# A change to a kernel

A Trainium2 kernel in raw Bass. Each change is traced through the code before it is run; then its result is given, and at the end why.

## The inputs

From the reference program:

~~~python
D_MODEL = 1024
BATCH = 1
SEQ = 256
DEPTH = 2
DEC_BATCH = 8
DEC_SEQ = 4
PAST_LEN = 2048
PAGE_SIZE = 128
MIX_WIDTH = D_MODEL
CONV_WIDTH = MIX_WIDTH // 2
CONV_K = 3
DN_HEADS = 4
DN_HEAD_DIM = (MIX_WIDTH - CONV_WIDTH) // DN_HEADS
DN_WIDTH = DN_HEADS * DN_HEAD_DIM
DN_CONV_K = 4
DN_CHUNK = 64
D_FF = 2816
N_EXPERTS = 8
TOP_K = 2
D_EXPERT = D_FF // 2
N_DENSE = (DEPTH + 1) // 2
N_MOE = DEPTH // 2
DEEPNORM_ALPHA = (2.0 * DEPTH) ** 0.25
DEEPNORM_BETA = (8.0 * DEPTH) ** -0.25
LN_EPS = 1e-5
RMS_EPS = 1e-6
OFF_CB = 0
OFF_CC = OFF_CB + CONV_WIDTH
OFF_CH = OFF_CC + CONV_WIDTH
OFF_QKV = OFF_CH + CONV_WIDTH
OFF_Z = OFF_QKV + 3 * DN_WIDTH
OFF_BETA = OFF_Z + DN_WIDTH
OFF_A = OFF_BETA + DN_HEADS
P_TOTAL = OFF_A + DN_HEADS
kernel_name = 'hymba_conv_gdn_deepnorm_adaln_step'
F32 = jnp.float32
_drawn_inputs = setup_inputs
def setup_inputs(seed: int = 0) -> dict:
    key = jax.random.key(seed)
    ks = jax.random.split(key, 32)
    nrm = jax.random.normal
    d = D_MODEL
    dt = jnp.exp(jax.random.uniform(ks[10], (DEPTH, DN_HEADS), F32, np.log(1e-3), np.log(1e-1)))
    return {
        'x_prompt': nrm(ks[0], (BATCH, SEQ, d), F32),
        'x_sample': nrm(ks[1], (DEC_BATCH, DEC_SEQ, d), F32),
        'state_conv': nrm(ks[2], (DEPTH, DEC_BATCH, CONV_K - 1, CONV_WIDTH), F32),
        'state_dn_conv': nrm(ks[3], (DEPTH, DEC_BATCH, DN_CONV_K - 1, 3 * DN_WIDTH), F32),
        'state_dn': 0.1 * nrm(ks[4], (DEPTH, DEC_BATCH, DN_HEADS, DN_HEAD_DIM, DN_HEAD_DIM), F32),
        'c_prompt': nrm(ks[5], (BATCH, d), F32),
        'c_sample': nrm(ks[6], (DEC_BATCH, d), F32),
        'w_in': nrm(ks[7], (DEPTH, d, P_TOTAL), F32) * d ** -0.5,
        'conv_w': nrm(ks[8], (DEPTH, CONV_K, CONV_WIDTH), F32) * CONV_K ** -0.5,
        'dn_conv_w': nrm(ks[9], (DEPTH, DN_CONV_K, 3 * DN_WIDTH), F32) * DN_CONV_K ** -0.5,
        'a_log': jnp.log(jax.random.uniform(ks[11], (DEPTH, DN_HEADS), F32, 1.0, 16.0)),
        'dt_bias': dt + jnp.log(-jnp.expm1(-dt)),
        'dn_norm_w': 1.0 + 0.02 * nrm(ks[12], (DEPTH, DN_HEAD_DIM), F32),
        'w_out': nrm(ks[13], (DEPTH, MIX_WIDTH, d), F32) * MIX_WIDTH ** -0.5 * DEEPNORM_BETA,
        'w_ada': nrm(ks[14], (DEPTH, d, 6 * d), F32) * d ** -0.5 * 0.2,
        'b_ada': 0.02 * nrm(ks[15], (DEPTH, 6 * d), F32),
        'ln_g': 1.0 + 0.02 * nrm(ks[16], (DEPTH, 2, d), F32),
        'ln_b': 0.02 * nrm(ks[17], (DEPTH, 2, d), F32),
        'w_ff_gate': nrm(ks[18], (N_DENSE, d, D_FF), F32) * d ** -0.5,
        'w_ff_up': nrm(ks[19], (N_DENSE, d, D_FF), F32) * d ** -0.5,
        'w_ff_down': nrm(ks[20], (N_DENSE, D_FF, d), F32) * D_FF ** -0.5 * DEEPNORM_BETA,
        'w_router': nrm(ks[21], (N_MOE, d, N_EXPERTS), F32) * d ** -0.5,
        'b_router': 0.01 * nrm(ks[22], (N_MOE, N_EXPERTS), F32),
        'w_exp_gate': nrm(ks[23], (N_MOE, N_EXPERTS, d, D_EXPERT), F32) * d ** -0.5,
        'w_exp_up': nrm(ks[24], (N_MOE, N_EXPERTS, d, D_EXPERT), F32) * d ** -0.5,
        'w_exp_down': nrm(ks[25], (N_MOE, N_EXPERTS, D_EXPERT, d), F32) * D_EXPERT ** -0.5 * DEEPNORM_BETA,
    }
def setup_inputs(seed=0):
    import zlib
    import numpy as np
    out = dict(_drawn_inputs(seed))
    spreads = {}
    factors = {'dn_norm_w': 7.359, 'b_router': 4.078}
    for name, (base, spread) in spreads.items():
        noise = np.random.default_rng([zlib.crc32(name.encode()), seed]).standard_normal(out[name].shape)
        drawn = base * np.exp(spread * noise) if base else spread * noise
        out[name] = jnp.asarray(drawn.astype(out[name].dtype))
    for name, factor in factors.items():
        out[name] = (out[name] * factor).astype(out[name].dtype)
    return out
~~~

## The kernel

This version passes the check below. Parts that the changes do not touch are left out, as marked.

~~~python
from contextlib import ExitStack
import concourse.bass as bass
from concourse import mybir
F32 = mybir.dt.float32
F32R = mybir.dt.float32r
ALU = mybir.AluOpType
ACT = mybir.ActivationFunctionType
AX_X = mybir.AxisListType.X
P = 128
D = 1024
KT = D // P
NP_ = 256
# ... lines 13 to 36 left out
NU = 9
DEC = 8
C1U = [1, 3, 5, 7, 8]
BLK = 2048
RAW = 6
SPLIT = 2
W_IN = [('k', 8), ('k', 9), ('q', 6), ('q', 7), ('v', 10), ('v', 11),
        ('z', 12), ('z', 13), ('c', 2), ('h', 4), ('c', 3), ('h', 5), ('b', 0), ('b', 1)]
ADA_CB = 6 * D // 512
# ... lines 46 to 52 stand in the diff
XDB = D // 256
XB = XUP + 2 * XDB
XRAW = 8
XSPLIT = 4
TT = 96
NTT = N // TT
# ... lines 59 to 63 left out
SPREAD = []
for _r in range(DENSE, NE):
    SLOT_OFF[_r] = sum(w_ for _, _, w_ in SLOTS)
    _rest = CAPS[_r] - P
    assert _rest <= P // 2
# ... lines 69 to 78 left out
NSLOT = sum(w_ for _, _, w_ in SLOTS)
TILES = {r: [i for i, t in enumerate(SLOTS) if t[0] == r] for r in range(DENSE, NE)}
# ... lines 81 to 103 left out
def columns(i, w_):
    step = 512 // SPREAD[i]
    return [(a, min(a + step, w_)) for a in range(0, w_, step)]
# ... lines 107 to 110 left out
    n_ = SLOTS[i][2]
# ... lines 112 to 119 left out
XG = x_blocks()
NX = len(XG)
XFIRST = [next(g for g, t in enumerate(XG) if t[0] == r) for r in range(NE)]
REST = [g for g, t in enumerate(XG) if t[0] >= DENSE and len(TILES[t[0]]) > 1]
# ... lines 124 to 130 left out
def steps_of():
# ... lines 132 to 136 left out
    def more_ada(n=1):
        for _ in range(n):
# ... lines 139 to 150 left out
    for l in range(DEPTH):
# ... lines 152 to 159 left out
        fill = [(m, t) for m in range(6, 14) for t in range(2)]
        def filler(n=1):
            for _ in range(n):
# ... lines 163 to 165 left out
        def solve(k, lev):
            s.append((k, l, lev, 'A'))
            s.append((k, l, lev, 'B'))
            if lev == 2:
                s.append((k, l, lev, 'C'))
        def one(*names):
            for name in names:
                s.append((name, l))
# ... lines 174 to 211 left out
        solve('X', 2)
        cv('v', 0)
        tile(l, 5, 0)
        solve('Y', 2)
        cv('v', 1)
        tile(l, 5, 1)
        solve('X', 4)
        one('gi')
        more_ada()
        solve('Y', 4)
# ... lines 222 to 225 left out
        solve('X', 8)
        one('qd')
        filler()
        solve('Y', 8)
        s.append(('st_out', l, 0))
        more_ada()
        solve('X', 16)
        s.append(('st_out', l, 1))
        filler()
        solve('Y', 16)
# ... lines 236 to 238 left out
        solve('X', 32)
        one('v8')
        filler()
        solve('Y', 32)
        more_ada()
        solve('X', 64)
        filler()
        solve('Y', 64)
# ... lines 247 to 289 left out
        if l == 0:
# ... lines 291 to 294 left out
            assert not ada
# ... lines 296 to 299 left out
    assert not ada and not last
# ... lines 301 to 306 left out
def banks_of(step):
    k = step[0]
    one = lambda *b: {x: 1 for x in b}
# ... lines 310 to 313 left out
    if k == 'ada':
        return one(4) if ada_ends(*step[1:]) else {}
# ... lines 316 to 321 left out
    if k in ('pt', 'wo'):
        return one(step[3])
# ... lines 324 to 332 left out
        return one(2, 3, 6)
    if k == 'tokv':
        return one(7, 2, 3)
    if k == 'att':
        return one(6, 7, 2)
    if k == 'kk':
# ... lines 339 to 346 stand in the diff
        return one(2, 3, 6)
    if k == 'c0':
        return one(7, 2, 3)
    if k == 'c1':
        return one(6, 3)
    if k == 'c2':
# ... lines 353 to 367 left out
        elif s[0] in ('pt', 'wo') and s[3] == 0:
# ... lines 369 to 403 left out
        LOADS += [('lo', _m + _b) for _b in range(FFN_BLOCKS)]
    for _b, _k in banks_of(_s).items():
        _f[_b] += _k
def slot_freed(slot):
    kind, v = LOADS[max(x for x in range(len(LOADS)) if x % RAW == slot)]
    if kind == 'lo':
# ... lines 410 to 415 stand in the diff
    return [(e, slice(64 * e, 64 * e + 32), slice(64 * e + 32, 64 * e + 64)) for e in range(2)]
def rep(ap, at, n):
    a = ap.unsqueeze(at)
    shape = list(a.shape)
    shape[at] = n
    return a.broadcast_to(shape)
def program(nc, ins, outs, steps=None):
    steps = STEPS if steps is None else steps
    with ExitStack() as ctx:
# ... lines 425 to 431 left out
        bank = [ctx.enter_context(nc.psum_tensor(f"bank{i}", [P, 512], F32)) for i in range(8)]
        full = [S(f"bank_full{i}") for i in range(8)]
        read = [S(f"bank_read{i}") for i in range(8)]
# ... lines 435 to 459 left out
        lev = {s: sb(f"lev{s}", [P, P]) for s in [1] + LEVELS}
# ... lines 461 to 466 left out
        par = sb("par", [P, 2, 2, NU])
# ... lines 468 to 474 left out
        base = nc.sbuf_base
        base = (base + 63) // 64 * 64
        limit = nc.sbuf_usable_end
        def at(name, off, shape, dt=F32):
            n = 1
            for x in shape[1:]:
                n *= x
            assert base + 4 * (off + n) <= limit, (name, base + 4 * (off + n) - limit)
            return nc.alloc_sbuf_tensor_at(name, shape, dt, offset=base + 4 * off)
        U = P * NU
# ... lines 485 to 489 left out
        T_O = o; o += U
        TT_O = o; o += U
        ATT_O = o; o += U
        KD_O = o; o += U
        VB_O = o; o += U
# ... lines 495 to 503 left out
        SD = at("SD", EXT_O, [P, NSEQ, H, P])
        QKV = at("QKV", QKV_O, [P, QT, N])
        M = nc.alloc_sbuf_tensor_at("M", [P, NU, P], F32, offset=uh_at)
        MT = nc.alloc_sbuf_tensor_at("MT", [P, NU, P], F32, offset=uh_at + 4 * U)
        V = at("V", QKV_O + 2 * U, [P, NU, P])
        OT = at("OT", QKV_O, [P, H, N])
# ... lines 510 to 518 stand in the diff
        NSC = at("NSC", QKV_O + 2 * U, [2 * 9, CT * P])
        ATT = at("ATT", ATT_O, [P, NU, P])
        RB = at("RB", ATT_O, [P, H, N])
        SIN = nc.alloc_sbuf_tensor_at("SIN", [3 * NSEQ, QT * P + CW], F32, offset=hi_at + 4 * BLK)
        SQQ = nc.alloc_sbuf_tensor_at("SQQ", [P, H, N], F32, offset=hi_at + 4 * BLK)
        KD = at("KD", KD_O, [P, NU, P])
        SQ = at("SQ", KD_O, [P, H, N])
        VB = at("VB", VB_O, [P, NU, P])
        GU = at("GU", VB_O, [P, NU, P])
# ... lines 528 to 536 left out
        X = nc.alloc_sbuf_tensor_at("X", [P, NU, P], F32, offset=hi_at)
        SQO = at("SQO", CB_O, [P, H, N])
        EG = at("EG", EG_O, [P, 5, P])
        CTM = nc.alloc_sbuf_tensor_at("CTM", [P, 2, N], F32, offset=hi_at + 4 * U)
        YTM = at("YTM", R_O, [P, CE])
        WIH = nc.alloc_sbuf_tensor_at("WIH", [P, KT, N], F32R, offset=uh_at)
        WIL = at("WIL", T_O, [P, KT, N], F32R)
# ... lines 544 to 552 left out
        XSQ = at("XSQ", TT_O, [P, KT, N])
        LNM = at("LNM", TT_O + KT * N, [P, N])
        LNR = at("LNR", TT_O + KT * N + N, [P, N])
        WTM = at("WTM", TT_O + KT * N + 2 * N, [P, 2, NS])
        UAB = at("UAB", TT_O + KT * N + 2 * N + 2 * NS, [P, 2, KT, 1 + NSEQ])
        XAB = at("XAB", TT_O + KT * N + 2 * N + 2 * NS + 2 * KT * (1 + NSEQ), [P, 2, KT])
# ... lines 559 to 565 left out
        def at_m(name, off, shape, dt=F32):
# ... lines 567 to 569 left out
            assert mask_at + 4 * (off + n) <= limit, (name, mask_at + 4 * (off + n) - limit)
# ... lines 571 to 633 left out
        def turned(r, ci):
# ... lines 635 to 637 left out
            for f in range(0, CHUNK[ci], 2):
                n_f = min(2, CHUNK[ci] - f)
                out.append((slice(4 * ci + f, 4 * ci + f + n_f), slice(0, w_),
                            bank[b0 + f // 2][:, 0:n_f * w_].rearrange("p (f w) -> p f w", f=n_f)))
            return out
        def x_lo(dve, g):
# ... lines 644 to 646 left out
            dve.tensor_tensor(lo_x[g % XRAW][:, 0:XG[g][2] * XG[g][3]], x_raw(g),
                              hi_x[g % XSPLIT][:, 0:XG[g][2] * XG[g][3]].bitcast(F32),
                              ALU.subtract).then_inc(S("x_lo_made"), 1)
        def walk(fn):
            fills = [0] * 8
            for i, s in enumerate(steps):
# ... lines 653 to 662 left out
        def _(sp):
# ... lines 664 to 676 left out
            def step(s, i, base):
# ... lines 678 to 752 left out
                elif k == 'moe':
                    wg, wu, wd = ins['w_exp_gate'], ins['w_exp_up'], ins['w_exp_down']
                    for g, (r, b, kk, w_) in enumerate(XG):
# ... lines 756 to 782 left out
            walk(step)
        @block.gpsimd
        def _(pool):
# ... lines 786 to 817 left out
            for s in [1] + LEVELS:
                v = lev[s][:, :].rearrange("p (b h j) -> p b h j", h=2, j=s)
# ... lines 820 to 844 left out
            for l in range(DEPTH):
                pool.wait_ge(S("vx_made"), l + 1)
                for q in range(2):
                    s4 = slice(4 * q, 4 * q + 4)
                    for h in range(H):
                        dec = EG[:, 4, h * NS:h * NS + NS].rearrange("p (s t) -> p s t", t=NT)[:, s4, NT - 1]
                        op = pool.tensor_tensor(SD[:, s4, h, :], SD[:, s4, h, :], rep(dec, 2, P), ALU.mult)
# ... lines 852 to 857 left out
        def _(pe):
            def fill(base, b, nth=1):
                if base[b] + nth - 1 > 0:
                    pe.wait_ge(read[b], base[b] + nth - 1)
# ... lines 862 to 873 left out
            def x_tiles(b, t, g, xh, xl, start=True, stop=True):
                _, _, kk, w_ = XG[g]
# ... lines 876 to 881 left out
            def slot_tiles(out, g, xh, xl, start, stop):
                _, _, kk, w_ = XG[g]
# ... lines 884 to 890 left out
            def rest_block(g):
# ... lines 892 to 921 left out
                for k in range(kk):
                    for q, (c0, c1) in enumerate(columns(i, w_)):
# ... lines 924 to 950 left out
            def step(s, i, base):
# ... lines 952 to 1090 left out
                elif k == 'sp':
                    pe.wait_ge(S("o_norm" if s[2] == 'o' else "norm_made"), l + 1 if s[2] == 'o' else 2 * l + 1 + (s[2] == 'q'))
                    src = RBO if s[2] == 'o' else RB
                    for h, b in enumerate((2, 3, 6, 7)):
# ... lines 1095 to 1097 left out
                elif k == 'gc':
                    pe.wait_ge(S("g_made"), l + 1)
                    fill(base, 2)
                    g = small[:, 64:64 + NU]
# ... lines 1102 to 1115 left out
                elif k == 'tokk' or k == 'tokv':
# ... lines 1117 to 1121 left out
                    for q, b in enumerate((2, 3, 6) if k == 'tokk' else (7, 2, 3)):
                        fill(base, b)
                        for x, u in enumerate([4 * q + y for y in range(4)] if q < 2 else [8]):
                            src = KV8[:, 0 if k == 'tokk' else 1, :] if u == DEC else \
# ... lines 1126 to 1128 left out
                elif k == 'att' or k == 'kk':
# ... lines 1130 to 1133 left out
                    for q, b in enumerate((6, 7, 2) if k == 'att' else (3, 6, 7)):
                        fill(base, b)
                        for x, u in enumerate([4 * q + y for y in range(4)] if q < 2 else [8]):
                            t0 = 0 if k == 'att' else H
                            if u == DEC:
                                wk, xq = KV8[:, 0, :], QKV[:, t0:t0 + H, NP_:N]
                            else:
                                cols = slice((u % 2) * P, (u % 2) * P + P)
                                wk, xq = QKV[:, H + u // 2, cols], QKV[:, t0 + u // 2, cols]
                            mm = pe.matmul(bank[b][:, x * P:x * P + P], wk, xq, start=True, stop=True)
                        mm.then_inc(full[b], 1)
                elif k == 'mt':
                    pe.wait_ge(S("m_made"), l + 1)
                    for q, b in enumerate((2, 3, 6)):
                        fill(base, b)
# ... lines 1149 to 1166 stand in the diff
                                               start=True, stop=True)
                                if x == len(us) - 1:
                                    mm.then_inc(full[GRP[s[3]][to]], 1)
                elif k == 'Y' and s[2] >= 32:
                    us = GRP[s[3]][2]
                    for to in ((0, 1) if s[2] == 32 else (0,)):
                        pe.wait_ge(read[GRP[s[3]][to]], base[GRP[s[3]][to]])
                    for to in ((0, 1) if s[2] == 32 else (1,)):
                        fill(base, GRP[s[3]][to])
                    for x, u in enumerate(us):
                        v = slice(x * s[2], x * s[2] + s[2])
                        for to, up, down in corners(s[2]):
                            b = GRP[s[3]][to if s[2] == 32 else 1]
                            if s[2] == 32:
                                pe.matmul(bank[b][down, v], TTm[down, u, down], X[down, u, up], start=True, stop=True)
                            mm = pe.matmul(bank[b][up, v], X[down, u, up], TTm[down, u, down], start=True, stop=True)
# ... lines 1183 to 1199 stand in the diff
                    fill(base, 2)
                    for h in range(H):
                        mm = pe.matmul(bank[2][:, h * P:h * P + P], R[:, h, :], TTm[:, 2 * h + 1, :], start=True, stop=True)
                    mm.then_inc(full[2], 1)
                    fill(base, 3)
                    pe.matmul(bank[3][:, 0:P], R[:, 4, :], TTm[:, DEC, :], start=True, stop=True).then_inc(full[3], 1)
                    fill(base, 6)
                    for h in range(H):
                        mm = pe.matmul(bank[6][:, h * P:h * P + P], TTm[:, 2 * h, :], VB[:, 2 * h, :], start=True, stop=True)
                    mm.then_inc(full[6], 1)
                elif k == 'c0':
# ... lines 1211 to 1223 left out
                    for x, m_ in enumerate((WM, QM)):
# ... lines 1225 to 1230 left out
                elif k == 'c1':
                    pe.wait_ge(read[2], base[2])
                    fill(base, 6)
                    for h in range(H):
                        pe.matmul(bank[6][:, h * P:h * P + P], TTm[:, 2 * h + 1, :], VB[:, 2 * h + 1, :], start=True, stop=False)
# ... lines 1236 to 1238 left out
                    pe.matmul(bank[3][:, 0:P], TTm[:, DEC, :], VB[:, DEC, :], start=True, stop=True).then_inc(full[3], 1)
                elif k == 'c2':
# ... lines 1241 to 1252 left out
                    pe.matmul(bank[3][:, 0:P], V[:, DEC, :], ATT[:, DEC, :], start=True, stop=False)
                    pe.matmul(bank[3][:, 0:P], WQ[:, 1, :], ident[:, :], start=False, stop=True).then_inc(full[3], 1)
                elif k == 'su':
# ... lines 1256 to 1259 left out
                    for h, b in enumerate((2, 3, 6, 7)):
                        pe.matmul(bank[b][:, :], KD[32 * h:32 * h + 32, DEC, :],
# ... lines 1262 to 1350 left out
                elif k == 'moe':
# ... lines 1352 to 1397 left out
                    for v, u in enumerate(UG_ORDER):
# ... lines 1399 to 1411 left out
                        for x, ut in enumerate((UTH, UTL)):
# ... lines 1413 to 1495 left out
                    def turn_rest(r, ci):
# ... lines 1497 to 1506 left out
                        for j, fs in enumerate(rest_tiles(i, ci)):
# ... lines 1508 to 1511 left out
                    def scatter(r, pair, banks):
                        for x, b in enumerate(banks):
# ... lines 1514 to 1519 left out
                        for i in TILES[r][1:]:
                            w_ = SLOTS[i][2]
                            for x, b in enumerate(banks):
                                d = 2 * pair + x
                                step = 512 // SPREAD[i]
                                q, c = d % 4 * P // step * w_, d // 4 * step + d * P % step
# ... lines 1526 to 1601 left out
                    for h in range(2):
                        pe.wait_ge(S("ysl_made"), halves_of(2 * (NE - DENSE) - 1 + h))
                        for c in range(3):
                            to = bank[Y_BANKS[c, h]][0:Y_ROWS[c], :]
                            v = slice(c * P, c * P + Y_ROWS[c])
# ... lines 1607 to 1609 left out
            walk(step)
        @block.scalar
        def _(act):
            def got(base, b, nth=1):
                act.wait_ge(full[b], base[b] + nth)
# ... lines 1615 to 1644 left out
            def step(s, i, base):
# ... lines 1646 to 1677 left out
                elif k == 'ba':
                    got(base, 7)
                    act.copy(pb[:, 0:N - NS], bank[7][:, 0:NP_])
                    act.copy(pb[:, NP_:NP_ + P].rearrange("p (h t) -> p h t", h=H), rep(bank[7][:, NP_:N], 1, H)).then_inc(read[7], 1)
# ... lines 1682 to 1760 left out
                elif k == 'tokk' or k == 'tokv':
# ... lines 1762 to 1764 left out
                    for q, b in enumerate((2, 3, 6) if k == 'tokk' else (7, 2, 3)):
                        got(base, b)
                        for x, u in enumerate([4 * q + y for y in range(4)] if q < 2 else [8]):
# ... lines 1768 to 1770 left out
                elif k == 'mt':
                    for q, b in enumerate((2, 3, 6)):
                        got(base, b)
                        us = slice(4 * q, 4 * q + 4) if q < 2 else slice(8, 9)
                        w_ = (us.stop - us.start) * P
                        act.copy(MT[:, us, :], bank[b][:, 0:w_]).then_inc(read[b], 1)
# ... lines 1777 to 1849 left out
                elif k == 'moe':
                    act.wait_ge(S("logits_made"), 1)
                    act.copy(pb[:, 0:N], bank[6][:, 0:N]).then_inc(S("logits_copied"), 1)
                    def ut_hi(x):
                        act.wait_ge(S("ut_full"), x + 1)
                        v = slice(x // NTT * 512, x // NTT * 512 + 512)
# ... lines 1856 to 1872 left out
                    for g in range(XFIRST[DENSE]):
# ... lines 1874 to 1896 left out
                        if r == DENSE - 1 and b == XUP + 1:
                            w_ = SLOTS[TILES[DENSE][0]][2]
                            v = slice(SLOTS[TILES[DENSE][0]][1], SLOTS[TILES[DENSE][0]][1] + w_)
                            act.activation(UGH[:, :, 0:w_], UG[:, :, v], ACT.Copy).then_inc(S("ugh_made"), 1)
                    for g in range(XFIRST[DENSE], NX):
# ... lines 1902 to 1911 left out
                        if len(TILES[r]) > 1 and b in (4, 8, 12):
# ... lines 1913 to 1915 left out
                            for j, fs in enumerate(rest_tiles(i, ci)):
# ... lines 1917 to 1945 left out
                        if b == 13 and r + 1 < NE:
                            act.wait_ge(S("x_mm"), XFIRST[r] + SUP)
                            w_ = SLOTS[TILES[r + 1][0]][2]
                            v = slice(SLOTS[TILES[r + 1][0]][1], SLOTS[TILES[r + 1][0]][1] + w_)
# ... lines 1950 to 1956 left out
                        elif b in (16, 17):
                            h = b - 16
                            act.wait_ge(S("x_mm"), g + 1)
                            for t, i in enumerate(TILES[r]):
# ... lines 1961 to 1975 left out
            walk(step)
# ... lines 1977 to 1979 left out
        def _(dve):
# ... lines 1981 to 1986 left out
            def got(base, b, nth=1):
                dve.wait_ge(full[b], base[b] + nth)
# ... lines 1989 to 1991 left out
            def add_scaled(src, d, l, g, tmp):
# ... lines 1993 to 1995 left out
                then(dve.tensor_tensor(tmp.rearrange("p (s t) -> p s t", s=NSEQ),
                                       src[:, NP_:N].rearrange("p (s t) -> p s t", s=NSEQ),
                                       rep(gate[:, 1:], 2, NT), ALU.mult))
                return dve.tensor_tensor(xT[:, d, NP_:N], tmp, xT[:, d, NP_:N], ALU.add)
            def make_u(U, fac, add, q):
                d = slice(2 * q, 2 * q + 2)
                v = U[:, d, NP_:N].rearrange("p k (s t) -> p k s t", s=NSEQ)
                xs = xT[:, d, NP_:N].rearrange("p k (s t) -> p k s t", s=NSEQ)
                dve.tensor_tensor(v, xs, rep(fac[:, d, 1:], 3, NT), ALU.mult).then_inc(S("u_scaled"), 1)
                count_u[0] += 1
                for d_ in (2 * q, 2 * q + 1):
                    dve.tensor_scalar(U[:, d_, 0:NP_], xT[:, d_, 0:NP_], fac[:, d_, 0:1], add[:, d_, 0:1],
                                      ALU.mult, ALU.add)
                dve.wait_ge(S("u_scaled"), count_u[0])
                dve.tensor_tensor(v, v, rep(add[:, d, 1:], 3, NT), ALU.add).then_inc(S("u_made"), 1)
            def u_low(l, q):
                dve.wait_ge(S("uh_made"), QTR * l + q + 1)
                v = slice(2 * q, 2 * q + 2)
                dve.tensor_tensor(UL[:, v, :], U32[:, v, :], UH[:, v, :].bitcast(F32), ALU.subtract).then_inc(S("u_split"), 1)
            def w_low(l, d, x):
                dve.wait_ge(S("w_hi"), KT * l + W_HI.index(d) + 1)
                dve.tensor_tensor(WIL[:, d, :], x, WIH[:, d, :].bitcast(F32), ALU.subtract).then_inc(S("w_split"), 1)
            def low(n, m, r, b):
# ... lines 2019 to 2021 left out
                dve.tensor_tensor(lo[s_][:, 0:cols], raw[:, (n + b) % RAW, 0:cols],
                                  hi[s_][:, 0:cols].bitcast(F32), ALU.subtract).then_inc(S("lo_made"), 1)
# ... lines 2024 to 2028 left out
            def step(s, i, base):
# ... lines 2030 to 2032 left out
                w = lambda j, n_=NU: small[:, j:j + n_]
# ... lines 2034 to 2037 left out
                elif k == 'params':
# ... lines 2039 to 2047 left out
                    then(dve.tensor_tensor(PTM[:, :, :], p4, rep(hm[:, :], 1, 4), ALU.mult))
# ... lines 2049 to 2054 left out
                elif k == 'adaT':
                    c = s[2]
                    got(base, 5)
                    for x in range(2 if paired(l, c) else 4):
# ... lines 2059 to 2064 left out
                        bias = rep(pT[:, 0, l * 48 + d0:l * 48 + d0 + 4], 2, 9)
# ... lines 2066 to 2081 left out
                elif k == 'ba2':
# ... lines 2083 to 2089 left out
                    then(dve.tensor_tensor(t8, tk[:, 2, :, :], rep(hm[:, :], 1, 2), ALU.mult))
# ... lines 2091 to 2094 left out
                elif k == 'gb':
# ... lines 2096 to 2101 left out
                    dve.tensor_tensor(GU[:, 0:8, :], rep(tri[:, :], 1, 8), rep(small[:, 64:72], 2, P), ALU.mult)
                    dve.tensor_scalar(GU[:, 8, :], tri4[:, :], small[:, 72:73], None, ALU.mult).then_inc(S("g_made"), 1)
                elif k in ('pt', 'wo'):
# ... lines 2105 to 2116 left out
                    else:
                        what, blk_ = W_IN[s[2]]
                        if what == 'h':
                            j = (blk_ - 4) * 2 + t
                            got(base, b)
                            for x, (dst, sl) in enumerate(zip(halves(CH[:, j, :], CK - 1), (slice(0, NP_), slice(NP_, N)))):
# ... lines 2123 to 2170 left out
                elif k == 'norm':
                    q0 = 0 if s[2] == 'q' else H
                    for h, b in enumerate((2, 3, 6, 7)):
# ... lines 2174 to 2185 left out
                elif k == 'gs':
# ... lines 2187 to 2189 left out
                    then(dve.tensor_tensor(w(160), w(176), w(144), ALU.subtract))
# ... lines 2191 to 2197 left out
                    for u in range(NU):
                        src = bank[(3, 6, 7)[u // 4]][:, (u % 4) * P:(u % 4) * P + P]
                        dve.tensor_scalar(GS[:, u, :], src, w(144 + u, 1), 0.0, ALU.subtract, ALU.max)
                        op = dve.tensor_scalar(GI[:, u, :], src, w(144 + u, 1), 0.0, ALU.subtract, ALU.min)
# ... lines 2202 to 2205 left out
                elif k == 'gx':
# ... lines 2207 to 2209 left out
                    dve.tensor_tensor(GS[:, 0:8, :], GS[:, 0:8, :], rep(lows[:, :], 1, 8), ALU.mult)
                    then(dve.tensor_tensor(GS[:, 8, :], GS[:, 8, :], lows4[:, :], ALU.mult))
                elif k == 'gi':
                    dve.wait_ge(S("gi_exp"), l + 1)
                    dve.tensor_tensor(GI[:, 0:8, :], GI[:, 0:8, :], rep(tri[:, :], 1, 8), ALU.mult)
# ... lines 2215 to 2225 left out
                elif k == 'tokk':
                    for q, b in enumerate((2, 3, 6)):
                        dve.wait_ge(S("kd_bank"), 3 * l + q + 1)
                        for x, u in enumerate([4 * q + y for y in range(4)] if q < 2 else [8]):
# ... lines 2230 to 2232 left out
                elif k == 'att':
                    for q, b in enumerate((6, 7, 2)):
                        got(base, b)
                        us = slice(4 * q, 4 * q + 4) if q < 2 else slice(8, 9)
                        w_ = (us.stop - us.start) * P
                        dve.tensor_tensor(ATT[:, us, :], bank[b][:, 0:w_].rearrange("p (u t) -> p u t", t=P), GI[:, us, :],
                                          ALU.mult).then_inc(read[b], 1)
                elif k == 'kk':
                    for u in range(NU):
# ... lines 2242 to 2250 left out
                    dve.wait_ge(read[7], base[7] + 1)
                    dve.nop().then_inc(S("m_made"), 1)
                elif k == 'tm':
                    then(dve.tensor_tensor(Tm[:, :, :], M[:, :, :], rep(lev[1][:, :], 1, NU), ALU.mult))
                    then(dve.tensor_tensor(Tm[:, :, :], rep(ident[:, :], 1, NU), Tm[:, :, :], ALU.subtract))
                    dve.wait_ge(read[6], base[6])
# ... lines 2257 to 2262 stand in the diff
                    if s[2] >= 32:
                        for to, up, down in corners(s[2]):
                            b = GRP[s[3]][to]
                            got(base, b)
                            dve.tensor_copy(X[down, us[0]:us[0] + n_, up],
                                            bank[b][down, 0:n_ * s[2]].rearrange("p (u t) -> p u t", u=n_)).then_inc(read[b], 1)
# ... lines 2269 to 2278 stand in the diff
                    if s[2] >= 32:
                        for to, up, down in corners(s[2]):
                            b = GRP[s[3]][to if s[2] == 32 else 1]
                            got(base, b)
                            src = lambda rows: bank[b][rows, 0:n_ * s[2]].rearrange("p (u t) -> p u t", u=n_)
                            if s[2] == 32:
                                v = Tm[down, us[0]:us[0] + n_, up]
                                dve.tensor_tensor(v, v, src(down), ALU.subtract)
                            v = TTm[up, us[0]:us[0] + n_, down]
                            dve.tensor_tensor(v, v, src(up), ALU.subtract).then_inc(read[b], 1)
                        for to, _, _ in corners(s[2]):
# ... lines 2290 to 2301 stand in the diff
                                    bank[6][:, :].rearrange("p (h t) -> p h t", h=H)).then_inc(read[6], 1)
                elif k == 'c0':
                    got(base, 2)
                    dve.tensor_copy(SP[:, :, :], bank[2][:, :].rearrange("p (h t) -> p h t", h=H)).then_inc(read[2], 1)
                    got(base, 3)
                    dve.tensor_copy(WQ[:, :, :], bank[3][:, 0:2 * P].rearrange("p (x j) -> p x j", x=2)).then_inc(read[3], 1)
                elif k == 'c1':
# ... lines 2309 to 2312 left out
                    dve.tensor_tensor(V[:, DEC, :], bank[3][:, 0:P], WQ[:, 0, :], ALU.subtract).then_inc(read[3], 1)
                    dve.wait_ge(read[3], base[3] + 1)
                    dve.tensor_tensor(VX[:, :, :], rep(V[:, DEC, :], 1, NSEQ), rep(mask8[:, :], 2, P),
# ... lines 2316 to 2331 left out
                elif k == 'sa':
                    q = s[2]
                    s4 = slice(4 * q, 4 * q + 4)
                    dve.wait_ge(S("sd_decayed"), 2 * l + q + 1)
                    for h, b in enumerate((2, 3, 6, 7)):
# ... lines 2337 to 2342 left out
                elif k == 'og':
                    nw = pT[:, 1, 64 + l:65 + l]
                    dve.wait_ge(S("o_z"), l + 1)
                    for h, b in enumerate((2, 3, 6, 7)):
# ... lines 2347 to 2353 left out
                elif k == 'lnm':
# ... lines 2355 to 2357 left out
                    for q in range(QTR):
                        v = xT[:, 2 * q:2 * q + 2, :]
                        dve.tensor_tensor(v, v, rep(LNM[:, :], 1, 2), ALU.subtract).then_inc(S("x_centred"), 1)
# ... lines 2361 to 2365 left out
                elif k == 'nu':
# ... lines 2367 to 2373 left out
                    dve.tensor_tensor(UAB[:, 0, :, :], sc_, rep(g_, 2, 1 + NSEQ), ALU.mult)
                    then(dve.tensor_tensor(UAB[:, 1, :, :], sc_, rep(b_, 2, 1 + NSEQ), ALU.mult))
# ... lines 2376 to 2385 left out
                    def scale(q):
                        v = xT[:, 2 * q:2 * q + 2, :]
                        dve.tensor_tensor(v, v, rep(LNR[:, :], 1, 2), ALU.mult).then_inc(S("x_scaled_ln"), 1)
# ... lines 2389 to 2401 left out
                elif k == 'ffn':
                    dve.wait_ge(S("sd_stored"), 16)
                    dve.wait_ge(S("sp_stored"), 16)
                    def finish(r, c):
# ... lines 2406 to 2418 left out
                        dve.tensor_tensor(HL[:, bass.ds(j * 2, 2), :], HF[:, :, :], HH[:, bass.ds(j * 2, 2), :].bitcast(F32),
                                          ALU.subtract).then_inc(S("h_split"), 1)
# ... lines 2421 to 2439 left out
                elif k == 'moe':
# ... lines 2441 to 2447 left out
                    def first_of(src, top, dst):
                        then(dve.tensor_tensor(EQ[:, :, :], src, rep(top, 2, NE), ALU.is_equal))
                        then(dve.tensor_tensor(EQ[:, :, :], EQ[:, :, :], rep(IDX[0:TT, :], 1, NTT), ALU.mult))
                        then(dve.tensor_reduce(red, EQ[:, :, :], AX_X, ALU.max))
                        then(dve.tensor_tensor(dst[:, :, :], EQ[:, :, :], rep(red, 2, NE), ALU.is_equal))
                    first_of(lg, top, SEL)
                    dve.tensor_tensor(PR[:, :, :], lg, rep(top, 2, NE), ALU.subtract).then_inc(S("logits_shifted"), 1)
# ... lines 2455 to 2459 left out
                    def ut_lo(x):
                        dve.wait_ge(S("uth_made"), x + 1)
                        v = slice(x // NTT * 512, x // NTT * 512 + 512)
                        dve.tensor_tensor(UTL[:, x % NTT, v], bank[x][0:TT, :], UTH[:, x % NTT, v].bitcast(F32),
                                          ALU.subtract).then_inc(S("utl_made"), 1)
# ... lines 2465 to 2469 left out
                    then(dve.tensor_tensor(RNX[:, :, :], rep(KEY[:, :], 1, NE), rep(KEY[:, :], 2, NE), ALU.is_le))
                    then(dve.tensor_reduce(NLE[:, :], RNX[:, :, :], AX_X, ALU.add))
                    then(dve.tensor_tensor(RNK[:, :, :], rep(NLE[:, :], 1, NE), rep(idx, 2, NE), ALU.is_equal))
                    then(dve.tensor_tensor(POSM[:, :, :], bank[6][0:TT, 4 * NE:7 * NE].rearrange("p (c j) -> p c j", c=NTT),
                                           SEL[:, :, :], ALU.mult))
                    rank_of = rep(RNK[:, :, :], 1, NTT)
                    then(dve.tensor_tensor(PP[:, :, :, :], rank_of, rep(POSM[:, :, :], 2, NE), ALU.mult))
                    then(dve.tensor_reduce(POSR[:, :, :], PP[:, :, :, :], AX_X, ALU.add))
                    def onehot(r):
                        dve.tensor_tensor(OH[:, :, SLOT_OFF[r]:SLOT_OFF[r] + CAPS[r]], rep(IOTA[:, 0:CAPS[r]], 1, NTT),
                                          rep(POSR[:, :, r], 2, CAPS[r]), ALU.is_equal).then_inc(S("onehot_made"), 1)
                    assert SLOT_OFF[DENSE + 2] >= UG_CUT[1]
# ... lines 2482 to 2487 left out
                    then(dve.tensor_tensor(RNX[:, :, :], RNK[:, :, :], rep(idx, 1, NE), ALU.mult))
# ... lines 2489 to 2494 left out
                    def gates():
# ... lines 2496 to 2499 left out
                        then(dve.tensor_tensor(PR[:, :, :], PR[:, :, :], rep(top, 2, NE), ALU.mult))
                        then(dve.tensor_tensor(PP[:, :, :, :], rank_of, rep(PR[:, :, :], 2, NE), ALU.mult))
                        then(dve.tensor_reduce(GATR[:, :, :], PP[:, :, :, :], AX_X, ALU.add))
                        for c in range(NTT):
                            op = dve.tensor_tensor(DG[:, :, c, :], rep(ident[0:TT, 0:TT], 1, DENSE),
                                                   rep(GATR[:, c, 0:DENSE], 2, TT), ALU.mult)
# ... lines 2506 to 2519 left out
                    for g in range(XFIRST[DENSE]):
# ... lines 2521 to 2525 left out
                        if b < XUP and b % 2 == 1:
# ... lines 2527 to 2536 left out
                            dve.tensor_tensor(XHL[:, 2 * j:2 * j + n_t, :], XHF[:, 0:n_t, :],
                                              XHH[:, 2 * j:2 * j + n_t, :].bitcast(F32), ALU.subtract).then_inc(S("xh_split"), 1)
# ... lines 2539 to 2549 left out
                        if r == DENSE - 1 and b == XUP + 2:
                            dve.wait_ge(S("ugh_made"), 1)
                            w_ = SLOTS[TILES[DENSE][0]][2]
                            v = slice(SLOTS[TILES[DENSE][0]][1], SLOTS[TILES[DENSE][0]][1] + w_)
                            dve.tensor_tensor(UGL[:, :, 0:w_], UG[:, :, v],
                                              UGH[:, :, 0:w_].bitcast(F32), ALU.subtract).then_inc(S("ugl_made"), 1)
# ... lines 2556 to 2563 left out
                    def add_slots(n_, pair, banks):
                        dve.wait_ge(S("sc_full"), n_ + 1)
                        for x, b in enumerate(banks):
                            op = add_scaled(bank[b], 2 * pair + x, l, 5, YTM2[:, x, :])
                        op.then_inc(S("sc_read"), 1)
                    for g in range(XFIRST[DENSE], NX):
# ... lines 2570 to 2593 left out
                        if b in (6, 10, 14):
                            ci = (b - 6) // 4
                            dve.wait_ge(S("slot_hh_made"), 3 * rs + ci + 1)
                            for v, w_, src in turned(r, ci):
                                op = dve.tensor_tensor(HLX[:, v, w_], src, HHX[:, v, w_].bitcast(F32), ALU.subtract)
                            op.then_inc(S("slot_hl_made"), 1)
                        if b == 14 and r + 1 < NE:
                            dve.wait_ge(S("ugh_made"), rs + 2)
                            w_ = SLOTS[TILES[r + 1][0]][2]
                            v = slice(SLOTS[TILES[r + 1][0]][1], SLOTS[TILES[r + 1][0]][1] + w_)
                            dve.tensor_tensor(UGL[:, :, 0:w_], UG[:, :, v], UGH[:, :, 0:w_].bitcast(F32),
                                              ALU.subtract).then_inc(S("ugl_made"), 1)
                        if r == NE - 1 and b in (16, 17):
                            h = b - 16
                            n_, v = CAPS[r], slice(512 * h, 512 * h + 512)
# ... lines 2609 to 2615 left out
                            dve.tensor_tensor(YSL[0:n_, 0, v], yf, YSH[0:n_, 0, v].bitcast(F32),
                                              ALU.subtract).then_inc(S("ysl_made"), 1)
                        elif b in (16, 17):
                            h = b - 16
                            dve.wait_ge(S("ysh_made"), 2 * rs + h + 1)
                            for t, i in enumerate(TILES[r]):
                                n_, c = SLOTS[i][2] * SPREAD[i], 512 // SPREAD[i]
                                v = slice(c * h, c * h + c)
                                dve.scalar_tensor_tensor(YSL[0:n_, t, v], bank[(4 if h else 6) + t][0:n_, 0:c],
                                                         GSL[0:n_, i:i + 1], YSH[0:n_, t, v].bitcast(F32),
                                                         ALU.mult, ALU.subtract).then_inc(S("ysl_made"), 1)
# ... lines 2627 to 2629 left out
                    for c in range(3):
                        rows = Y_ROWS[c]
                        dve.wait_ge(S("y_made"), c + 1)
                        for h in range(2):
                            v = slice(512 * h, 512 * h + 512)
                            op = dve.scalar_tensor_tensor(ZO[0:rows, c, v], bank[Y_BANKS[c, h]][0:rows, :], MV[0:rows, c, 0:1],
                                                          GLB[0:rows, 0, v], ALU.subtract, ALU.mult)
# ... lines 2637 to 2640 left out
            walk(step)
# ... lines 2642 to 2646 left out
def kernel(**inputs):
# ... lines 2648 to 2657 left out
    for i, shape in enumerate(_OUTS):
# ... lines 2659 to 2662 left out
~~~

## The check

Each version is built for the chip and then run in the instruction-level simulator with its race detector on. The run must end, and the outputs must be finite and agree with the reference within bounds. A version can fail by a data race, a semaphore race, a deadlock, NaN or inf, wrong values, a read of memory that it has not written, or a refusal by the build. The simulator fills memory that was never written with NaN and refuses most reads of bytes that still belong to an earlier tile.

## Change 1, to the kernel above

~~~diff
--- before.py
+++ after.py
@@ -46,7 +46,7 @@
 LEVELS = [2, 4, 8, 16, 32, 64]
 W_HI = [0, 1, 2, 4, 5, 6, 7, 3]
 W_LOW = [0, 1, 4, 5, 6, 7, 2, 3]
-GRP = {'A': (2, 3, [0, 1, 2, 3]), 'B': (6, 7, [4, 5, 6, 7]), 'C': (2, 3, [8])}
+GRP = {'A': (2, 3, [0, 1, 2, 3]), 'B': (6, 7, [4, 5, 6, 7])}
 XCB = -(-DX // 256)
 XUP = 2 * XCB
 XD_K = [6, XT - 6]
@@ -339,8 +339,10 @@
         return one(3, 6, 7)
     if k == 'mt':
         return one(2, 3, 6)
+    if k in 'XY' and step[3] == 'C':
+        return one(5)
     if k == 'X':
-        return one(*GRP[step[3]][:2 if step[2] == 32 else 1])
+        return one(*GRP[step[3]][:1 if step[2] == 64 else 2])
     if k == 'Y':
         return one(*(GRP[step[3]][:2] if step[2] < 64 else GRP[step[3]][1:2]))
     if k == 'wt':
@@ -410,6 +412,8 @@
         return lo_of(v)
     return ("bank_full1", v) if kind == 'tile' else ("ada_used", v + 1)
 M_END = FFN_BLOCKS
+def diagonal(grp):
+    return [(GRP[grp][y], slice(32 * g, 32 * g + 32)) for y, g in enumerate((0, 1) if grp == 'A' else (2, 3))]
 def corners(s):
     if s == 64:
         return [(0, slice(0, 64), slice(64, 128))]
@@ -510,9 +514,10 @@
         RBO = at("RBO", QKV_O + U, [P, H, N])
         CH = at("CH", CH_O, [P, CT, CE])
         Z = at("Z", Z_O, [P, H, N])
-        Tm = at("Tm", T_O, [P, NU, P])
+        assert TT_O == T_O + U
+        Tboth = at("Tboth", T_O, [P, 2, NU, P])
+        Tm, TTm = Tboth[:, 0, :, :], Tboth[:, 1, :, :]
         GS = nc.alloc_sbuf_tensor_at("GS", [P, NU, P], F32, offset=lo_at)
-        TTm = at("TTm", TT_O, [P, NU, P])
         GI = nc.alloc_sbuf_tensor_at("GI", [P, NU, P], F32, offset=lo_at + 4 * BLK)
         U32 = at("U32", T_O, [P, KT, N])
         NST = nc.alloc_sbuf_tensor_at("NST", [3 * 9, QT * P], F32, offset=hi_at + 4 * BLK)
@@ -1149,18 +1154,28 @@
                         for x, u in enumerate([4 * q + y for y in range(4)] if q < 2 else [8]):
                             mm = pe.transpose(bank[b][:, x * P:x * P + P], M[:, u, :], ident[:, :])
                         mm.then_inc(full[b], 1)
+                elif k == 'X' and s[3] == 'C':
+                    fill(base, 5)
+                    pe.matmul(bank[5][:, 0:P], MT[:, DEC, :], Tm[:, DEC, :], start=True, stop=True).then_inc(full[5], 1)
+                elif k == 'Y' and s[3] == 'C':
+                    fill(base, 5)
+                    pe.matmul(bank[5][:, 0:P], X[:, DEC, :], TTm[:, DEC, :], start=True, stop=True).then_inc(full[5], 1)
                 elif k == 'X':
                     b, _, us = GRP[s[3]]
                     if s[2] == 2:
                         pe.wait_ge(S("t_made"), l + 1)
                     fill(base, b)
                     if s[2] < 32:
-                        for x, u in enumerate(us):
-                            mm = pe.matmul(bank[b][:, x * P:x * P + P], MT[:, u, :], Tm[:, u, :], start=True, stop=True)
-                        mm.then_inc(full[b], 1)
+                        fill(base, GRP[s[3]][1])
+                        for u in range(DEC):
+                            for b, v in diagonal(s[3]):
+                                mm = pe.matmul(bank[b][v, 32 * u:32 * u + 32], MT[v, u, v], Tm[v, u, v], start=True, stop=True)
+                                if u == DEC - 1:
+                                    mm.then_inc(full[b], 1)
                     else:
                         if s[2] == 32:
-                            fill(base, GRP[s[3]][1])
+                            for b in (2, 3, 6, 7):
+                                fill(base, b)
                         for x, u in enumerate(us):
                             for to, up, down in corners(s[2]):
                                 mm = pe.matmul(bank[GRP[s[3]][to]][down, x * s[2]:x * s[2] + s[2]], MT[up, u, down], Tm[up, u, up],
@@ -1183,17 +1198,14 @@
                             if x == len(us) - 1:
                                 mm.then_inc(full[b], 1)
                 elif k == 'Y':
-                    b, bt, us = GRP[s[3]]
-                    pe.wait_ge(read[b], base[b])
-                    if s[2] < 64:
+                    for b, _ in diagonal(s[3]):
                         fill(base, b)
-                        for x, u in enumerate(us):
-                            mm = pe.matmul(bank[b][:, x * P:x * P + P], TTm[:, u, :], X[:, u, :], start=True, stop=True)
-                        mm.then_inc(full[b], 1)
-                    fill(base, bt)
-                    for x, u in enumerate(us):
-                        mm = pe.matmul(bank[bt][:, x * P:x * P + P], X[:, u, :], TTm[:, u, :], start=True, stop=True)
-                    mm.then_inc(full[bt], 1)
+                    for u in range(DEC):
+                        for b, v in diagonal(s[3]):
+                            pe.matmul(bank[b][v, 32 * u:32 * u + 32], TTm[v, u, v], X[v, u, v], start=True, stop=True)
+                            mm = pe.matmul(bank[b][v, 32 * (DEC + u):32 * (DEC + u) + 32], X[v, u, v], TTm[v, u, v], start=True, stop=True)
+                            if u == DEC - 1:
+                                mm.then_inc(full[b], 1)
                 elif k == 'wt':
                     for b in (3, 7):
                         pe.wait_ge(read[b], base[b])
@@ -2257,6 +2269,28 @@
                     then(dve.tensor_tensor(TTm[:, :, :], MT[:, :, :], rep(lev1T[:, :], 1, NU), ALU.mult))
                     dve.tensor_tensor(TTm[:, :, :], rep(ident[:, :], 1, NU), TTm[:, :, :], ALU.subtract).then_inc(S("t_made"), 1)
                     dve.wait_ge(S("t_made"), l + 1)
+                elif k == 'X' and s[3] == 'C':
+                    got(base, 5)
+                    dve.tensor_tensor(X[:, DEC, :], bank[5][:, 0:P], lev[2][:, :], ALU.mult).then_inc(read[5], 1)
+                elif k == 'Y' and s[3] == 'C':
+                    got(base, 5)
+                    dve.tensor_tensor(TTm[:, DEC, :], TTm[:, DEC, :], bank[5][:, 0:P], ALU.subtract).then_inc(read[5], 1)
+                    dve.wait_ge(read[5], base[5] + 1)
+                elif k == 'X' and s[2] < 32:
+                    for b, v in diagonal(s[3]):
+                        got(base, b)
+                        dve.tensor_tensor(X[v, 0:DEC, v], bank[b][v, 0:32 * DEC].rearrange("p (u t) -> p u t", u=DEC),
+                                          rep(lev[s[2]][v, v], 1, DEC), ALU.mult).then_inc(read[b], 1)
+                    for b, _ in diagonal(s[3]):
+                        dve.wait_ge(read[b], base[b] + 1)
+                elif k == 'Y' and s[2] < 32:
+                    for b, v in diagonal(s[3]):
+                        got(base, b)
+                        both = Tboth[v, :, 0:DEC, v]
+                        dve.tensor_tensor(both, both, bank[b][v, :].rearrange("p (x u t) -> p x u t", x=2, u=DEC),
+                                          ALU.subtract).then_inc(read[b], 1)
+                    for b, _ in diagonal(s[3]):
+                        dve.wait_ge(read[b], base[b] + 1)
                 elif k == 'X':
                     b, _, us = GRP[s[3]]
                     n_ = len(us)
@@ -2269,10 +2303,6 @@
                         for to, _, _ in corners(s[2]):
                             dve.wait_ge(read[GRP[s[3]][to]], base[GRP[s[3]][to]] + 1)
                         return
-                    got(base, b)
-                    dve.tensor_tensor(X[:, us[0]:us[0] + n_, :], bank[b][:, 0:n_ * P].rearrange("p (u t) -> p u t", t=P),
-                                      rep(lev[s[2]][:, :], 1, n_), ALU.mult).then_inc(read[b], 1)
-                    dve.wait_ge(read[b], base[b] + 1)
                 elif k == 'Y':
                     b, bt, us = GRP[s[3]]
                     n_ = len(us)
@@ -2290,12 +2320,6 @@
                             b = GRP[s[3]][to if s[2] == 32 else 1]
                             dve.wait_ge(read[b], base[b] + 1)
                         return
-                    for t_, bb in ((Tm, b), (TTm, bt)):
-                        got(base, bb)
-                        v = t_[:, us[0]:us[0] + n_, :]
-                        dve.tensor_tensor(v, v, bank[bb][:, 0:n_ * P].rearrange("p (u t) -> p u t", t=P),
-                                          ALU.subtract).then_inc(read[bb], 1)
-                    dve.wait_ge(read[bt], base[bt] + 1)
                 elif k == 'wt':
                     got(base, 6)
                     dve.tensor_copy(V[:, 0:8, :].rearrange("p (h c) t -> p h c t", c=2)[:, :, 0, :],
~~~

### Trace

1. Hunks in order.
- `GRP` loses its 'C' entry (banks 2, 3, unit 8).
- `banks_of`: X and Y of 'C' count one fill of bank 5. X of A or B counts two banks below level 64 and one at 64.
- New `diagonal`: A gives bank 2 with partitions 0:32 and bank 3 with 32:64. B gives bank 6 with 64:96 and bank 7 with 96:128.
- `Tm` and `TTm` become views of `Tboth` [128, 2, 9, 128] at T_O.
- PE X: a 'C' branch on bank 5. Levels 2 to 16 use 32x32 blocks over units 0..7. Level 32 waits on four banks.
- PE Y below 32: both products of a quadrant go into one bank, at columns 32u and 32(8+u).
- DVE: 'C' branches, and per-quadrant X and Y updates with waits on `read[b]`. The old full-width forms are removed.

2. Counts. Is `k in 'XY'` true for other names? It is a substring test; names such as 'pt' or 'ba' are not substrings, and `step[3]` is evaluated only for X or Y. For X at 2, 4, 8 and 16, A counts {2:1, 3:1}. On PE, `if u == DEC - 1: mm.then_inc(full[b], 1)` fires at u=7 once per bank. DVE increments `read[b]` once per bank. Y below 32 counts `GRP[..][:2]`, again one per bank on both sides. X 32 has two corners, so two banks. X 64 has one corner (`to` 0) and counts `[:1]`. Y 64 counts `[1:2]` and is unchanged. 'C' makes one `full[5]` and one `read[5]` each in X and in Y. The counts agree.

3. Is the algebra preserved on diagonal blocks? After `tm`, Tm = I - M*lev1, and before level s, T is block diagonal in s-blocks. The level-s correction lies in 2s-blocks, at most 32 wide for s up to 16. `matmul(bank[b][v, ...], MT[v,u,v], Tm[v,u,v])` gives M[v,:]T[:,v], because T[k,v] is zero for k outside v. The mask `lev[s][v, v]` keeps the right part. In Y, `TTm[v,u,v]` against `X[v,u,v]` gives T X in the x=0 half, and `X` against `TTm` gives (T X)^T in the x=1 half. `rearrange("p (x u t) -> p x u t", x=2, u=DEC)` puts x=0 against Tm and x=1 against TTm. For u=7 the TTm columns are 32*15=480 to 512, the bank's end. For u=3 they are 96:128 and 352:384. The algebra holds.

4. Are any entries that used to be rewritten now stale or unwritten? For units 0..7, X is written only at [v, u, v] for levels 2 to 16. Level 32 writes `X[down, us, up]` before Y 32 reads exactly that. Level 64 writes rows 64:128, columns 0:64 in full before Y 64 reads them. Off-diagonal blocks of Tm and TTm were written by `tm` over all units (zeros there); the old updates subtracted masked zeros. X 64 reads Tm[0:64, u, 0:64], whose upper right block keeps its zero. No unwritten byte is read. DVE X reads 256 PSUM columns and Y reads 512, all written by u=0..7.

5. PE against DVE, levels 2 to 16. X 2 A waits on `t_made`, then on banks 2 and 3. `t_made` covers both T matrices. For MT, `dve.wait_ge(read[6], base[6])` stands before the TTm product, and ACT fills MT from banks 2, 3, 6 in that order with increments attached. X 2 B waits on `t_made` too, then on 6 and 7. At Y 2 A, `fill(base, 2)` and `fill(base, 3)` wait for the X read increments, each attached to the op that writes its quadrant of X. At X 4 A the same fills cover Y 2 A's writes of quadrants 0 and 1 for all eight units; B covers 2 and 3. A never reads a B quadrant at these levels.

6. Does DVE overwrite operands still in use? Y on bank 2 writes Tboth[0:32] after `full[2]`, carried by the last bank-2 matmul. PE matmuls complete in program order, so everything earlier has read its operands. Bank-3 matmuls that may still run read partitions 32:64 only. The X writes are covered likewise: the next X's `full` follows the previous Y's matmuls. DVE's own read after write on Tboth is covered by `dve.wait_ge(read[b], base[b] + 1)` for both banks after Y.

7. Level 32 changes ownership: X 32 A reads units 0..3 at quadrants 0 and 2, the latter finished by Y 16 B. Would banks 2 and 3 alone suffice? No, but `for b in (2, 3, 6, 7): fill(base, b)` includes Y 16 B's fills. For X 32 B, base[2] and base[3] include X 32 A, so PE waits for DVE's reads of that step; its `full` increments are already issued on PE, so no cycle arises. Y 32 reads TTm[down,u,down] in quadrants 1 and 3, covered by the same waits at X 32. By X 64 the bank assignment is by unit again, and Y 32's increments cover the new blocks.

8. Unit 8. X C follows X A and B in PE order, so `t_made` has passed. PE waits on `read[5]`, writes bank 5, and DVE writes `X[:, DEC, :]` with the increment attached. Y C waits for it through `fill(base, 5)`. Its product X^T TT updates TTm. Tm[:, DEC] is no longer updated; do printed lines need it? X from level 4 up takes `range(DEC)` or units 0..7; `wt` and `c1` read `TTm[:, DEC, :]`. Some of c0 and c2 is left out, but their printed products do not use Tm.
The TTm write must reach `wt`, which waits on `read[3]` and `read[7]`, not 5. DVE executes `dve.wait_ge(read[5], base[5] + 1)` after it and only later issues Y 64's increments, so the order is transitive. This closes.

9. One other printed user of bank 5 is `adaT`, read by DVE through `got(base, 5)`. Interleaved adaT steps only raise base, and both sides count in step order. Its PE lines are left out; nothing printed holds bank 5 across steps. Increments of `read[5]` by the new steps follow `full[5]`, which follows PE's wait for all older reads, so no wait can be met by a stray increment. The same chain keeps bank 3 and 7 counters ordered at their earlier use in X.

10. Bank conflicts and tiles. The Trainium skill's "PSUM — Partial Sum Buffer" page says that two unordered TensorE writes from different row tiles of one tiling mode into one bank and quadrant collide. Within X or Y at levels 2 to 16, bank 2 gets row tile 0 only, bank 3 tile 32, bank 6 tile 64, bank 7 tile 96. Later level-32 writes into these banks follow waits for reads of the previous fill. Every matmul has start and stop set, so clearing `has_written` harms no open sum. DVE touches a bank only after its final matmul, and PE refills only after the read.

11. Operand legality. `Tboth[v, :, 0:DEC, v]` has steps 1152, 128, 1: a partition dim and three free dims. The passing `make_u` uses an operand of that rank with a zero step, [2, 8, 4]. Each new DVE op has one PSUM and one SBUF input, starting at 0, 32, 64 or 96. Output equals input element for element. PE blocks at 96 match tile (96, 96), with the output in the same quadrant.
Is the space larger? Tboth needs 2*1152=2304 floats, exactly the old two regions, since `T_O = o; o += U` precedes TT_O; the assert holds. Slicing a view again is a form already used, as in `EG[...].rearrange(...)[:, s4, NT - 1]`.

12. Removed lines. The DVE `return` remains inside `s[2] >= 32`, and the lower levels are caught by earlier branches, so no level falls through. No printed line still reads GRP['C']; the PE and DVE 'C' branches stand before every GRP lookup. The first use of hi_at by X now spans units 0..7 on partitions 0:64 instead of units 0..3; the waits guarding that region against earlier tenants are partly left out, but the first X write still comes after `full[2]` of X 2 A, as before.

13. No fault was found. The riskiest new access is X 32 A reading Tm quadrant 2 that Y 16 B writes, and the four-bank `fill` loop closes it; next is TTm of unit 8, closed by DVE's wait on `read[5]`. The remaining risk sits in omitted lines around bank 5 and Tm. The forecast is a pass.

Verdict before the run: it passes the check (chance of passing: 89 in 100).

### Result

The version passed the check. It also gave the right result on a Trainium2 chip.

## Why change 1 passed

A near version failed with a data race:

~~~text
RaceCondition: Single-core race (core 0)
WRITE(Tboth_60) without proper synchronization with prior op READ(Tboth_60) which is PE instruction #714, but this WRITE is only synchronized with PE instructions through #698.
Prior Instruction I-2165 :  PE Matmult out=[dt.float32@bank3_set+49152:[[512, 32], [1, 32]]] in=[dt.float32@Tboth_60_set+147520:[[2304, 32], [1, 32]], dt.float32@MT_54_set+73824:[[1152, 32], [1, 32]]] start_tensor_calc=True stop_tensor_calc=True tile_size=(32, 32) tile_position=(64, 96) 
[cut]
~~~

From that version to this one:

~~~diff
--- before.py
+++ after.py
@@ -1175,5 +1175,6 @@
                     else:
                         if s[2] == 32:
-                            fill(base, GRP[s[3]][1])
+                            for b in (2, 3, 6, 7):
+                                fill(base, b)
                         for x, u in enumerate(us):
                             for to, up, down in corners(s[2]):
~~~

The weakest point is the handover from levels 2 to 16, split by partition quadrant, to level 32, split by unit. `diagonal('B')` gives quadrants 64:96 and 96:128 to banks 6 and 7, for all eight units. X 32 A takes units 0..3 and reads `Tm[up, u, up]` with up = 0:32 and 64:96. It therefore needs Y 16 B's update of quadrant 2. `for b in (2, 3, 6, 7): fill(base, b)` makes PE wait for that update's `read[6]` increment.

The near version waited only on banks 2 and 3 for group A. Its message fits exactly. PE #714 writes bank 3 at 49152 = 96 * 512. It reads Tboth at 147520 = 64 * 2304 + 64, which is `Tm[64:96, 0, 64:96]`, and MT at 73824 = 64 * 1152 + 96. That is X 32 A, unit 0, second corner. The unordered writer is likely DVE's Y 16 B update. It follows `full[6]` (likely #698), which says nothing of a later PE read.

The rule comes from the message and the code: a semaphore count orders only what precedes its increment.

The trace in hindsight. The forecast was right. Step 7 decided it, naming the quadrant 2 read and the four-bank loop.

One slip, in step 11: "Output equals input element for element" holds only for the Y updates. The X ops write `X` from PSUM and `lev`.

Steps 8, 9 and 12 left doubts on omitted lines: other uses of Tm, bank 5's PE side, and earlier tenants of X's bytes. The simulator's pass finds no fault there. The chip run gave the right result.

To carry over. When work over a shared buffer changes from a split by partition quadrant to a split by unit, check that the first step of the new split waits for every bank whose reader updated the quadrants it reads, not only for its own output banks.
